# A change to a kernel

A Trainium2 kernel in raw Bass. Each change is traced through the code before it is run; then its result is given, and at the end why.

## The inputs

From the reference program:

~~~python
D_MODEL = 1024
BATCH = 1
SEQ = 512
DEPTH = 1
HG_HEADS = 8
HG_DK = 128
HG_DV = D_MODEL // HG_HEADS
HG_CHUNK = 64
RET_HEADS = 8
RET_DV = D_MODEL // RET_HEADS
RET_DK = RET_DV // 2
RET_CHUNK = 128
ROPE_BASE = 10000.0
EPS = 1e-6
HG_Q = HG_HEADS * HG_DK
HG_V = HG_HEADS * HG_DV
RET_Q = RET_HEADS * RET_DK
RET_V = RET_HEADS * RET_DV
SPLITS = [HG_Q, HG_Q, HG_V, HG_V, RET_Q, RET_Q, RET_V, RET_V, D_MODEL, D_MODEL]
D_IN = sum(SPLITS)
DEPTH_2 = 2
N_A_LAYERS = DEPTH_2 // 2
N_B_LAYERS = DEPTH_2 - N_A_LAYERS
CONV_WIDTH = 31
HEAD_DIM = 64
N_HEADS = D_MODEL // HEAD_DIM
N_KV_HEADS = N_HEADS // 4
GROUP = N_HEADS // N_KV_HEADS
WINDOW = 128
BLOCK = 128
N_BUCKETS = 32
MAX_DISTANCE = 128
D_FF = -(-8 * D_MODEL // (3 * 256)) * 256
NEG_INF = -1e30
_drawn_inputs = setup_inputs
def setup_inputs(seed=0):
    out = dict(first_inputs(seed))
    for name, value in second_inputs(seed + 1).items():
        if name != "x":
            out[name + "_2"] = value
    return out
def setup_inputs(seed=0):
    import zlib
    import numpy as np
    out = dict(_drawn_inputs(seed))
    spreads = {}
    factors = {'norm_g': 3.268,
     'b_ada': 3.12,
     'hg_lb_logits': 7.003,
     'hg_norm_g': 8.0,
     'ret_norm_g': 8.0,
     'conv_b_pw1_2': 3.627,
     'conv_ln_b_2': 3.868,
     'norm_kv_2': 4.274,
     'sinks_2': 8.0}
    for name, (base, spread) in spreads.items():
        noise = np.random.default_rng([zlib.crc32(name.encode()), seed]).standard_normal(out[name].shape)
        drawn = base * np.exp(spread * noise) if base else spread * noise
        out[name] = __import__('jax').numpy.asarray(drawn.astype(out[name].dtype))
    for name, factor in factors.items():
        out[name] = (out[name] * factor).astype(out[name].dtype)
    return out
~~~

## The kernel

This version passes the check below. Parts that the changes do not touch are left out, as marked.

~~~python
from contextlib import ExitStack
import numpy as np
import concourse.bass as bass
from concourse import mybir
F32 = mybir.dt.float32
F32R = mybir.dt.float32r
I32 = mybir.dt.int32
ACT = mybir.ActivationFunctionType
ALU = mybir.AluOpType
AX_X = mybir.AxisListType.X
P = 128
T = 512
D = 1024
KC = D // P
NT = T // P
SLOTS = 4
# ... lines 17 to 19 left out
LEVELS = 7
TINY = 1e-19
RET_DK = 64
TAPS = 31
# ... lines 24 to 26 left out
AH = 16
KVH = 4
HD = 64
BAND = 256
# ... lines 31 to 37 stand in the diff
TAP_GROUP = 8
TAP_GROUPS = -(-TAPS // TAP_GROUP)
PAIR_CHUNKS = 20
def phase_starts():
# ... lines 42 to 47 left out
    at, starts = 0, {}
# ... lines 49 to 53 left out
START, QUADS = phase_starts()
VEC = {}
_at = 0
for _name, _n in (("norm_g", KC), ("b_ada", 3 * KC), ("lb0", KC), ("lb1", KC), ("hg_norm_g", KC),
# ... lines 58 to 60 left out
    VEC[_name] = _at
    _at += _n
# ... lines 63 to 69 stand in the diff
        self.base, self.local, self.i, self.per = 0, 0, None, 0
    def enter(self, i, per):
# ... lines 72 to 75 left out
    def mark(self, ins):
        ins.then_inc(self.sem, 1)
        self.local += 1
        return self.local
    def wait(self, local=None):
        v = self.base + (self.local if local is None else local)
        self.eng.wait_ge(self.sem, v if self.i is None else self.i * self.per + v)
    def done(self, ins):
        self.mark(ins)
        self.wait()
def program(nc, weights, ada_in, c_in, xT, vec_in, sinks_in, rel_in, rot_in, ret_tab, lvl_in, eye_in, tri_in, hot_in, ident_in,
            rel_scratch, outT):
    ctx = ExitStack()
    with ctx:
        def sb(name, shape, dt=F32, where=ctx):
            return where.enter_context(nc.sbuf_tensor(name, shape, dt))
        def sem(name):
            return ctx.enter_context(nc.semaphore(name))
        w_raw = sb("w_raw", [P, SLOTS, D])
        w_hi = sb("w_hi", [P, SLOTS, D], F32R)
        w_lo = sb("w_lo", [P, SLOTS, D], F32R)
# ... lines 97 to 101 left out
        x0 = sb("x0", [P, KC, T], where=xa_mem)
        xa_mem.close()
        xa_hi = sb("xa_hi", [P, KC, T], F32R)
        xa_lo = sb("xa_lo", [P, KC, T], F32R)
        vec = sb("vec", [P, VECS])
        ones = sb("ones", [P, P])
        ident = sb("ident", [P, P])
        eps_col = sb("eps_col", [P, 1])
        mod = sb("mod", [P, 3 * KC])
# ... lines 111 to 114 left out
        rstd = sb("rstd", [P, T])
        hbuf = sb("hbuf", [P, 4, T])
        sink = sb("sink", [P, AH])
        neg_max = sb("neg_max", [P, 2, NT])
        row_max = sb("row_max", [P, 2, NT])
# ... lines 120 to 122 left out
        first = ExitStack()
# ... lines 124 to 126 left out
        lvl_mask = sb("lvl_mask", [P, LEVELS, P // 2], I32, where=first)
        eye_mask = sb("eye_mask", [P, P], I32, where=first)
        lower = sb("lower", [P, KC], where=first)
# ... lines 130 to 137 stand in the diff
        ada_mem.close()
        mixed = sb("mixed", [P, KC, T], where=first)
        kt = sb("kt", [P, LEVELS, T], where=first)
        qt = sb("qt", [P, LEVELS, T // 2], where=first)
# ... lines 142 to 145 left out
        q_far = sb("q_far", [P, 6, P], where=first)
        k_far = sb("k_far", [P, 3, P], where=first)
        val = sb("val", [P, NT, 2, 2 * P], where=first)
        rqk = sb("rqk", [P, 2, T], where=first)
        gates = sb("gates", [P, 4, T], where=first)
        unit = sb("unit", [P, 2, T], where=first)
# ... lines 152 to 158 left out
        bias = sb("bias", [P, AH, BAND], where=second)
# ... lines 160 to 170 left out
        conv = sb("conv", [P, KC, T], where=conv_mem)
# ... lines 172 to 176 left out
        scores = sb("scores", [P, 2, NT, BAND], where=attn_mem)
# ... lines 178 to 183 left out
        gps = ctx.enter_context(nc.psum_tensor("gps", [P, SLOTS, T], F32))
        aps = ctx.enter_context(nc.psum_tensor("aps", [P, 4, T], F32))
        raw_in = [sem(f"raw_in{j}") for j in range(SLOTS)]
        hi_ready = [sem(f"hi_ready{j}") for j in range(SLOTS)]
        lo_ready = [sem(f"lo_ready{j}") for j in range(SLOTS)]
        tile_done = [sem(f"tile_done{j}") for j in range(SLOTS)]
        evicted = [sem(f"evicted{j}") for j in range(SLOTS)]
        bank_full = [sem(f"bank_full{b}") for b in range(4)]
        taken = [sem(f"taken{b}") for b in range(4)]
        act_own = sem("act_own")
        dve_own = sem("dve_own")
# ... lines 195 to 209 stand in the diff
        sq_ready = sem("sq_ready")
        sq_used = sem("sq_used")
# ... lines 212 to 215 left out
        rstd_ready = sem("rstd_ready")
        h_ready = sem("h_ready")
        xh_ready = sem("xh_ready")
        x_ready = sem("x_ready")
# ... lines 220 to 224 left out
        prep_done = sem("prep_done")
        rot_ready = sem("rot_ready")
        passed = sem("passed")
        osq_ready = sem("osq_ready")
        hnorm = sem("hnorm")
        gate_sig = sem("gate_sig")
        gates_used = sem("gates_used")
        mixed_ready = sem("mixed_ready")
        m_hi = sem("m_hi")
        m_lo = sem("m_lo")
        rel_full = sem("rel_full")
# ... lines 236 to 249 left out
        conv_copied = sem("conv_copied")
        conv_done = sem("conv_done")
        conv_sum = sem("conv_sum")
# ... lines 253 to 259 stand in the diff
        pt_full = sem("pt_full")
# ... lines 261 to 270 left out
        def vcol(name, c=0):
            return vec[:, VEC[name] + c:VEC[name] + c + 1]
        def vdyn(name, c):
            return vec[:, bass.ds(c + VEC[name], 1)]
        def diag(at):
            return at[:, :].rearrange("p (t s) -> p t s", s=T + P)[:, :, 0:P]
        def halves(ap, level):
            size = P >> level
            v = ap.rearrange("p (n s) -> p n s", s=size)
            h = size // 2
# ... lines 281 to 286 stand in the diff
        for n in range(7):
# ... lines 288 to 294 stand in the diff
        U_AV = ((13, 14), (28, 29))
        U_NORM = ((15, 16), (30, 31))
        USES = 8
# ... lines 298 to 311 stand in the diff
            sp.wait_ge(out_done, 16 * KC)
        @block.gpsimd
        def _(pool):
            TT = nc.gpsimd.tensor_tensor
            for j in range(SLOTS):
                pool.sem_inc(lo_ready[j], 1)
# ... lines 318 to 324 stand in the diff
                w_low(START["pw1"], j)
            def scale(I, n, c):
                at = bass.ds(c, 1)
                pool.wait_ge(evicted[2 * n + 1], I + 2)
                pool.sem_inc(passed, 1)
                TT(glu[:, at, PAD:], glu[:, at, PAD:], lnv[:, None, :], ALU.mult)
                TT(conv[:, at, :], conv[:, at, :], lnv[:, None, :], ALU.mult).then_inc(scaled, 1)
            def diagonals(g, m):
                k = slice(g * TAP_GROUP, (g + 1) * TAP_GROUP) if isinstance(g, int) else bass.ds(g * TAP_GROUP, TAP_GROUP)
                shape = [P, TAP_GROUP, P]
                for diag, tap in ((diag_hi, tap_hi), (diag_lo, tap_lo)):
                    last = TT(diag[:, k, :], ident[:, None, :].to_broadcast(shape),
# ... lines 337 to 378 left out
            for m in range(1, PE_CONV):
# ... lines 380 to 385 left out
                if m == 1:
# ... lines 387 to 395 stand in the diff
            w_low(START["pw2"], 3)
            with pool.Fori(START["pw2"] + 1, QUADS) as i:
# ... lines 398 to 400 left out
        def _(act):
            own = Steps(act, act_own)
            def w_high(I, j):
                act.wait_ge(raw_in[j], I * 16 + 16)
                act.wait_ge(tile_done[j], I + 1)
                nc.scalar.copy(w_hi[:, j, :], w_raw[:, j, :]).then_inc(hi_ready[j], 1)
            def ahead(I, j):
                if not isinstance(I, int) or I * SLOTS + j + 3 < QUADS * SLOTS:
                    w_high(I + (j + 3) // SLOTS, (j + 3) % SLOTS)
            def full(I, j):
                act.wait_ge(tile_done[j], I + 2)
                return gps[:, j, :]
            def tables():
                nc.scalar.preload_act_table_set(LN)
            def rms_square(n, c, src):
                if c >= 2:
                    act.wait_ge(sum_done, SUMS[n] - KC + c - 1)
                nc.scalar.activation(sq[:, c % 2, :], src, ACT.Square).then_inc(sq_ready, 1)
            def rms_finish(n):
                act.wait_ge(sum_done, SUMS[n])
                own.done(nc.scalar.activation(lnv[:], aps[:, 0, :], ACT.Ln, bias=eps_col[:], scale=1.0 / D))
                nc.scalar.activation(rstd[:], lnv[:], ACT.Exp, scale=-0.5).then_inc(rstd_ready, 1)
            def gain_high(dst, c, gain):
# ... lines 424 to 438 stand in the diff
            nc.scalar.activation(lbt[:, 2:4, :], lbt[:, 0:2, :], ACT.Exp).then_inc(lb_exp, 1)
            act.wait_ge(x_in, 16)
            for c in range(KC):
                rms_square(RMS_MIX, c, x0[:, c, :])
# ... lines 443 to 454 stand in the diff
                def chunk(c):
                    ahead(at(c), c % SLOTS)
                    return full(at(c), c % SLOTS)
# ... lines 458 to 485 left out
                for e in range(2):
                    nc.scalar.activation(forget[:, e, :], chunk(e), ACT.Sigmoid).then_inc(evicted[e], 1)
                act.wait_ge(gates_used, p * 4 + 1)
                for e in range(2):
                    nc.scalar.activation(sq[:, e, :], chunk(2 + e), ACT.Sigmoid).then_inc(q_sig, 1)
# ... lines 491 to 494 left out
                act.dma_start(gates[:], ret_tab[bass.ds(p, 1)].rearrange("a p n t -> p (a n) t")).then_inc(tabs_in, 16)
                ahead(at(4), 0)
# ... lines 497 to 502 stand in the diff
                    ahead(at(c + 1), (c + 1) % SLOTS)
                    for n in range(2):
                        b = gps[:, (c + n) % SLOTS, :]
                        nc.scalar.copy(val[:, 2 * n:2 * n + 2, r, :], b.rearrange("p (t v) -> p t v", t=2))\
# ... lines 507 to 512 stand in the diff
                values(8, 1)
# ... lines 514 to 520 stand in the diff
                            act.wait_ge(gates_used, p * 4 + (1 + e + 1))
                        nc.scalar.activation(sq[:, e, :], b, ACT.Sigmoid).then_inc(gate_sig, 1)
                    else:
                        act.wait_ge(evicted[(c - 2) % SLOTS], at(c - 2) + 2)
                        nc.scalar.activation(sq[:, e, :], b, ACT.Sigmoid).then_inc(evicted[c % SLOTS], 1)
# ... lines 526 to 535 left out
                gate_product(17, 1, True)
# ... lines 537 to 544 stand in the diff
                if c in (0, KC - 1):
                    act.wait_ge(mixed_ready, 2 * PAIRS + (0 if c == 0 else 1))
                nc.scalar.copy(xa_hi[:, c, :], mixed[:, c, :]).then_inc(m_hi, 1)
# ... lines 548 to 550 left out
            nc.scalar.copy(tap_hi[:], taps[:, :, DVE_CONV:]).then_inc(taps_high, 1)
# ... lines 552 to 674 left out
            def attention_exp(c):
                for e in range(2):
                    hh = 2 * c + e
                    act.wait_ge(max_ready, hh + 1)
                    for n in range(NT):
                        s = scores[:, e, n, P if n == 0 else 0:BAND]
                        nc.scalar.activation(s, s, ACT.Exp, bias=neg_max[:, e, n:n + 1],
                                             accum_out=row_sum[:, e, n:n + 1])
# ... lines 683 to 695 left out
        @block.vector
# ... lines 697 to 702 stand in the diff
            for j in range(SLOTS):
                dve.sem_inc(evicted[j], 1)
                dve.sem_inc(taken[j], 1)
# ... lines 706 to 730 stand in the diff
                STT(lo[:, c, :], res[:, c, :], gain(c), hi[:, c, :].bitcast(F32), ALU.mult, ALU.subtract).then_inc(x_ready, 1)
            nc.vector.memset(ones[:], 1.0)
            nc.vector.memset(eps_col[:], EPS).then_inc(made, 1)
            own.done(nc.vector.memset(reset[:], 1.0))
            own.done(nc.vector.memset(reset[:, :].rearrange("p (t s) -> p t s", s=P)[:, :, 0:1], 0.0))
            dve.wait_ge(vec_loaded, 16)
            l0, l1 = (vec[:, VEC[n]:VEC[n] + KC] for n in ("lb0", "lb1"))
# ... lines 738 to 747 stand in the diff
            own.done(TT(lower[:], lbt[:, 2, :], lbt[:, 1, :], ALU.mult))
            own.done(TS(one_minus[:], lower[:], -1.0, 1.0, ALU.mult, ALU.add))
            own.done(TT(conv_gain[:], vec[:, VEC["final_g"]:VEC["final_g"] + KC], vec[:, VEC["norm_mix"]:VEC["norm_mix"] + KC],
# ... lines 751 to 766 stand in the diff
                def at(c):
                    return p * (PAIR_CHUNKS // SLOTS) + (START["pairs"] + c // SLOTS)
                def chunk(c):
                    return full(at(c), c % SLOTS)
                def was_evicted(c):
                    dve.wait_ge(evicted[c % SLOTS], at(c) + 2)
# ... lines 773 to 777 left out
                def exponents(e):
                    x = cum[:, e, :]
                    for level in range(LEVELS):
                        left, right, mid = halves(x, level)
# ... lines 782 to 785 left out
                    TT(hbuf[:, 0, :].rearrange("p (t s) -> p t s", s=P),
                       tiles[:, :, P - 1:P].to_broadcast([P, NT, P]), tiles, ALU.subtract).then_inc(exps_ready, 1)
# ... lines 788 to 798 stand in the diff
                    TT(q_far[:, 3, :], qe[:, 2 * P:3 * P], grow[:, 2 * P:3 * P], ALU.mult)
# ... lines 800 to 807 stand in the diff
                        b = bank(u + n)
                        dve.sem_inc(passed, 1)
                        for m, level in enumerate(levels):
# ... lines 811 to 850 left out
                TS(forget[:], forget[:], TINY, None, ALU.max).then_inc(f_ready, 1)
                for e in range(2):
                    dve.wait_ge(q_sig, p * 2 + (e + 1))
                    TT(q[:, e, :], gps[:, 2 + e, :], sq[:, e, :], ALU.mult).then_inc(evicted[2 + e], 1)
                dve.wait_ge(logf_ready, p + 1)
                for e in range(2):
                    own.mark(nc.vector.tensor_tensor_scan(cum[:, e, :], reset[:], forget[:, e, :], 0.0, ALU.mult, ALU.add))
                own.wait()
                exponents(0)
# ... lines 860 to 865 stand in the diff
                decayed(1)
                dve.wait_ge(tabs_in, p * 16 + 16)
                for n in range(2):
                    was_evicted(6 + n)
                    u = U_ROT + n
                    TT(unit[:, n, :], bank(u), gates[:, 2 * n + 1, :], ALU.mult).then_inc(taken[u % 4], 1)
# ... lines 872 to 882 stand in the diff
                causal(0)
# ... lines 884 to 961 left out
            def convolve(chunks):
# ... lines 963 to 966 left out
                for k in range(TAPS):
                    for n, c in enumerate(chunks):
                        out, src = conv[:, bass.ds(c, 1), :], glu[:, bass.ds(c, 1), k:k + T]
# ... lines 970 to 975 left out
                own.wait()
                dve.sem_inc(conv_done, 1)
# ... lines 978 to 982 left out
            dve.wait_ge(mean_done, 1)
            for c in range(KC):
# ... lines 985 to 991 stand in the diff
                dve.wait_ge(rstd_ready, norm + 1)
                for part, n in enumerate(FF_PARTS):
                    f0 = layer * FF_CHUNKS + sum(FF_PARTS[:part])
                    with dve.Fori(0, n // 2) as i:
                        I = i + START[f"up{layer}{part}"]
                        for m in range(2):
                            h = hbuf[:, 2 * m, :]
                            dve.wait_ge(ff_lo, i * 2 + (f0 + m + 1))
                            TT(sq[:, m, :], full(I, 2 * m), rstd[:], ALU.mult).then_inc(evicted[2 * m], 1)
# ... lines 1001 to 1007 left out
                    if part < len(FF_PARTS) - 1:
                        with dve.Fori(0, KC // SLOTS) as i:
                            for j in range(SLOTS):
                                r = res[:, bass.ds(i * SLOTS + j, 1), :]
                                full(i + START[f"down{layer}{part}"], j)
                                TT(r, gps[:, j:j + 1, :], r, ALU.add).then_inc(evicted[j], 1)
                residual(f"down{layer}{len(FF_PARTS) - 1}", n_next, build=build)
            ffn(0, xa_hi, xa_lo, RMS_FF0, RMS_ATTN, (X_KV, lambda c: vcol("norm_kv", c), xb_hi, xb_lo))
            for c in range(KC):
                gain_low(X_Q, c, lambda c: vcol("norm_mix", KC + c), xa_hi, xa_lo)
# ... lines 1018 to 1024 stand in the diff
                    .then_inc(evicted[c % SLOTS], 1)
            def attention_max(c):
# ... lines 1027 to 1040 stand in the diff
                    dve.wait_ge(exp_ready, hh + 1)
                    own.done(TT(row_max[:, e, :], row_sum[:, e, :], sink_exp[:, e, :], ALU.add))
# ... lines 1043 to 1046 left out
            def attention_low(c):
                dve.wait_ge(o_hi, c + 1)
                TT(xb_lo[:, c, :], gps[:, (c + 3) % SLOTS, :], xb_hi[:, c, :].bitcast(F32), ALU.subtract).then_inc(o_lo, 1)
# ... lines 1050 to 1063 left out
        def _(pe):
# ... lines 1065 to 1070 left out
            def dense(I, j, x, blocks=KC, operand=None, part=None):
# ... lines 1072 to 1074 left out
                for k in range(k0, k1):
# ... lines 1076 to 1080 left out
                    last = mm(gps[:, j, :], w_lo[:, j, w], x[0][:, k, :], start=False, stop=k == blocks - 1)
                if k1 == blocks:
                    last.then_inc(tile_done[j], 1)
            def dense_tokens(I, j, x):
                ready(I, j)
                ready(I, j + 1)
                for t in range(NT):
                    tok = slice(t * P, (t + 1) * P)
                    out = gps[:, j + t // 2, 2 * (t % 2) * P:2 * (t % 2 + 1) * P]
                    for k in range(KC):
                        w = slice(k * P, (k + 1) * P)
                        wh, wl = w_hi[:, j:j + 2, w], w_lo[:, j:j + 2, w]
                        mm(out, x[0][:, k, tok], wh, start=k == 0, stop=False)
# ... lines 1094 to 1106 stand in the diff
            def sum_running(n, double=False, columns=False):
                pe.wait_ge(sq_used, USED[n] + KC - 2)
                pe.wait_ge(sq_ready, KC * n + KC)
                mm(aps[:, 0, :], ones[:], lnv[:], start=True, stop=False)
                last = mm(aps[:, 0, :], ones[:], sq[:, 1, :], start=False, stop=True)
                if double:
                    mm(aps[:, 1, :], ones[:], hbuf[:, 2, :], start=True, stop=False)
                    last = mm(aps[:, 1, :], ones[:], hbuf[:, 1, :], start=False, stop=True)
                if columns:
                    for t in range(NT):
                        tok = slice(t * P, (t + 1) * P)
                        mm(aps[:, 2, t:t + 1], lnv[:, tok], ones[:, 0:1], start=True, stop=False)
                        last = mm(aps[:, 2, t:t + 1], sq[:, 1, tok], ones[:, 0:1], start=False, stop=True)
                last.then_inc(sum_done, 1)
            def x_wait(b):
                return lambda k: pe.wait_ge(x_ready, KC * b + k + 1)
            xa, xb = (xa_hi, xa_lo), (xb_hi, xb_lo)
# ... lines 1124 to 1130 stand in the diff
                    return p * (PAIR_CHUNKS // SLOTS) + (START["pairs"] + c // SLOTS)
                def feature(c):
                    dense(at(c), c % SLOTS, xa, operand=x_wait(X_MIX) if c == 0 else None)
                def bank(u):
                    pe.wait_ge(taken[u % 4], p * USES + (u // 4 + 1))
                    return aps[:, u % 4, :]
# ... lines 1137 to 1145 stand in the diff
                                h = P // 2
                                o = m * T // 2 + t * h
                                last = mm(b[:, o:o + h], kt[:, level, t * P:(t + 1) * P], qt[:, level, t * h:(t + 1) * h],
                                          start=True, stop=True)
                        last.then_inc(bank_full[(u + n) % 4], 1)
                    u += len(LEVEL_BANKS)
                    b = bank(u)
                    for t in range(NT):
# ... lines 1154 to 1159 stand in the diff
                    b = bank(u + 2)
                    mm(b[:, 0:2 * P], k_far[:, 1, :], q_far[:, 3:5, :].rearrange("p n t -> p (n t)"), start=True, stop=True)
                    mm(b[:, 2 * P:3 * P], k_far[:, 2, :], q_far[:, 5, :], start=True, stop=True)\
                        .then_inc(bank_full[(u + 2) % 4], 1)
                def rotate():
                    for n in range(2):
                        u = U_ROT + n
                        pe.wait_ge(evicted[2 + n], at(6 + n) + 2)
                        mm(bank(u), rot[:], rqk[:, n, :], start=True, stop=True).then_inc(bank_full[u % 4], 1)
# ... lines 1169 to 1175 left out
                def attend(e, r):
# ... lines 1177 to 1188 left out
                    for j in range(NT):
                        last = mm(b[:, j * P:], val[:, j, r, e * P:(e + 1) * P], at_x[:, j * (T + P):(j + 1) * T],
                                  start=j == 0, stop=j == NT - 1)
                    last.then_inc(bank_full[u % 4], 1)
                def head_sum(e, r):
                    u = U_NORM[e][r]
                    pe.wait_ge(osq_ready, p * 4 + (2 * e + r + 1))
                    mm(bank(u), ones[:], hbuf[:, 2 + r, :], start=True, stop=True).then_inc(bank_full[u % 4], 1)
# ... lines 1197 to 1199 left out
                feature(6)
                feature(7)
# ... lines 1202 to 1209 stand in the diff
                attend(0, 0)
                feature(14)
# ... lines 1212 to 1242 left out
            for m in range(PE_CONV):
                pe.wait_ge(glu_low, m + 1)
                if m >= 2:
                    pe.wait_ge(conv_copied, m - 1)
                for k in range(TAPS):
                    if k % TAP_GROUP == 0:
                        pe.wait_ge(diag_ready, m * TAP_GROUPS + k // TAP_GROUP + 1)
                    out, src = aps[:, 2 + m % 2, :], slice(k, k + T)
                    mm(out, diag_hi[:, k, :], glu_hi[:, m % 2, src], start=k == 0, stop=False)
                    mm(out, diag_hi[:, k, :], glu_lo[:, m % 2, src], start=False, stop=False)
                    last = mm(out, diag_lo[:, k, :], glu_hi[:, m % 2, src], start=False, stop=k == TAPS - 1)
                    if k == TAPS - 1:
# ... lines 1255 to 1266 stand in the diff
            def ffn(layer_n, b, norm, x, hidden):
                for part, n in enumerate(FF_PARTS):
                    f0 = layer_n * FF_CHUNKS + sum(FF_PARTS[:part])
                    up = f"up{layer_n}{part}"
                    if part == 0:
                        layer_then(up, n // 2, x, x_wait(b), lambda: sum_running(norm))
# ... lines 1273 to 1339 left out
def chunk(w):
    blocks = w.shape[0] // P
    out = np.zeros((P, KC * P), np.float32)
    out[:, :blocks * P] = w.reshape(blocks, P, P).transpose(1, 0, 2).reshape(P, blocks * P)
    return out
# ... lines 1345 to 1347 left out
def weight_stream(w_ada, w_in, w_out, pw1, pw2, w_kv, w_q, w_o, up, down):
    def cols(w, c):
# ... lines 1350 to 1355 stand in the diff
    rv, rz, ga, gb = (5 * KC + n * KC for n in range(4))
    for p in range(PAIRS):
# ... lines 1358 to 1364 stand in the diff
    for c in range(KC):
        out += [cols(pw1, c), cols(pw1, KC + c)]
    out += [cols(pw2, c) for c in range(KC)]
    heads = head_order()
    for layer in range(2):
# ... lines 1370 to 1375 left out
        for n in FF_PARTS:
            for c in range(f, f + n):
                out += [cols(up[layer], c), cols(up[layer], FF_CHUNKS + c)]
            out += [cols(down[layer][f * P:(f + n) * P], c) for c in range(KC)]
            f += n
# ... lines 1381 to 1387 stand in the diff
    inv = (np.float32(1.0) / np.power(np.float32(10000.0), lin)).astype(np.float32)
# ... lines 1389 to 1405 left out
    for level in range(LEVELS):
        size = P >> level
        right = [t for t in range(P) if t % size >= size // 2]
# ... lines 1409 to 1448 left out
    aps = {k: nc.dram_tensor(f"{k}_dram", v.shape, mybir.dt.from_np(v.dtype), kind="ExternalInput").ap()
           for k, v in arrays.items()}
# ... lines 1451 to 1455 left out
~~~

## The check

Each version is built for the chip and then run in the instruction-level simulator with its race detector on. The run must end, and the outputs must be finite and agree with the reference within bounds. A version can fail by a data race, a semaphore race, a deadlock, NaN or inf, wrong values, a read of memory that it has not written, or a refusal by the build. The simulator fills memory that was never written with NaN and refuses most reads of bytes that still belong to an earlier tile.

## Change 1, to the kernel above

~~~diff
--- before.py
+++ after.py
@@ -31,7 +31,6 @@
 REACH = 383
 NEG = -1e30
 ADA_CHUNKS = 2 * KC
-ADA_LOAD = 2
 DVE_CONV = 5
 GLU_LOOP = DVE_CONV // 2
 PE_CONV = KC - DVE_CONV
@@ -63,7 +62,7 @@
 VECS = _at
 CONSTS = 16 * 6
 LN = "natural_log"
-PAIR_STEPS = 21
+PAIR_STEPS = 37
 class Steps:
     def __init__(self, eng, sem):
         self.eng, self.sem = eng, sem
@@ -130,8 +129,7 @@
         one_minus = sb("one_minus", [P, KC], where=first)
         mix_gain = sb("mix_gain", [P, KC], where=first)
         lbt = sb("lbt", [P, 4, KC], where=first)
-        c_act = sb("c_act", [P, KC], where=first)
-        c_pair = sb("c_pair", [P, KC, 2], F32R, where=first)
+        gate_sum = sb("gate_sum", [P, 2], where=first)
         ada_mem = ExitStack()
         ada_w = sb("ada_w", [P, ADA_CHUNKS, D], where=ada_mem)
         c_wide = sb("c_wide", [P, 2, D], where=ada_mem)
@@ -195,15 +193,13 @@
         consts_in = sem("consts_in")
         vec_loaded = sem("vec_loaded")
         c_loaded = sem("c_loaded")
-        ada_loaded = [sem(f"ada_loaded{n}") for n in range(ADA_CHUNKS // ADA_LOAD)]
+        ada_loaded = [sem(f"ada_loaded{n}") for n in range(KC)]
         c_wide_ready = sem("c_wide_ready")
         x_in = sem("x_in")
         tabs_in = sem("tabs_in")
         res_in = sem("res_in")
         hot_in_sem = sem("hot_in_sem")
         made = sem("made")
-        c_sig = sem("c_sig")
-        c_ready = sem("c_ready")
         lb_shift = sem("lb_shift")
         lb_exp = sem("lb_exp")
         mod_ready = sem("mod_ready")
@@ -253,7 +249,6 @@
         mean_done = sem("mean_done")
         center_done = sem("center_done")
         s_full = sem("s_full")
-        s_taken = sem("s_taken")
         max_ready = sem("max_ready")
         exp_ready = sem("exp_ready")
         p_ready = sem("p_ready")
@@ -281,6 +276,7 @@
             return v[:, :, 0:h], v[:, :, h:size], v[:, :, h - 1:h].to_broadcast([P, T // size, h])
         FAR = ((0, 0, 3), (1, 3, 5), (2, 5, 6))
         LEVEL_BANKS = ((0, 1), (2, 3), (4, 5), (6,))
+        PREP_SPLIT = 2
         RMS_MIX, RMS_FIRST, RMS_LN, RMS_FF0, RMS_ATTN, RMS_FF1, RMS_LAST = range(7)
         SUMS = {}
         USED = {}
@@ -288,7 +284,6 @@
             SUMS[n] = SUMS.get(n - 1, 0) + (KC if n in (RMS_MIX, RMS_LN) else 1)
             USED[n] = USED.get(n - 1, 0) + (KC - 2 if n - 1 in (RMS_FIRST, RMS_FF0, RMS_ATTN, RMS_FF1) else 0)
         X_MIX, X_CONV_IN, X_PW2, X_FF0, X_KV, X_Q, X_FF1 = range(7)
-        H_BUILDS = {X_MIX: (RMS_MIX, 0), X_PW2: (RMS_LN, 1)}
         U_LV = (0, 17)
         U_ROT = 7
         U_SC = (9, 24)
@@ -298,14 +293,21 @@
         block = ctx.enter_context(nc.Block())
         @block.sync
         def _(sp):
-            for n in range(ADA_CHUNKS // ADA_LOAD):
-                c = slice(n * ADA_LOAD, (n + 1) * ADA_LOAD)
-                sp.dma_start(ada_w[:, c, :], ada_in[c].rearrange("c p k -> p c k")).then_inc(ada_loaded[n], 16)
-            with sp.Fori(0, QUADS) as i:
+            def load(I, j):
+                sp.dma_start(w_raw[:, j, :], weights[bass.ds(I * SLOTS + j, 1)].rearrange("a p c -> p (a c)"))\
+                  .then_inc(raw_in[j], 16)
+            sp.dma_start(x0[:], xT.rearrange("(k p) t -> p k t", p=P)).then_inc(x_in, 16)
+            for c in range(KC):
+                if c == KC - 2:
+                    load(0, 0)
+                sp.dma_start(ada_w[:, 2 * c:2 * c + 2, :], ada_in[2 * c:2 * c + 2].rearrange("c p k -> p c k"))\
+                  .then_inc(ada_loaded[c], 16)
+            for j in range(1, SLOTS):
+                load(0, j)
+            with sp.Fori(1, QUADS) as i:
                 for j in range(SLOTS):
                     sp.wait_ge(lo_ready[j], i + 1)
-                    sp.dma_start(w_raw[:, j, :], weights[bass.ds(i * SLOTS + j, 1)].rearrange("a p c -> p (a c)"))\
-                      .then_inc(raw_in[j], 16)
+                    load(i, j)
             for c in range(KC):
                 sp.wait_ge(y_ready, c + 1)
                 sp.dma_start(outT[c * P:(c + 1) * P, :], y[:, c, :]).then_inc(out_done, 16)
@@ -318,7 +320,14 @@
             def w_low(I, j):
                 pool.wait_ge(hi_ready[j], I + 1)
                 TT(w_lo[:, j, :], w_raw[:, j, :], w_hi[:, j, :].bitcast(F32), ALU.subtract).then_inc(lo_ready[j], 1)
-            with pool.Fori(0, START["pw1"]) as i:
+            for c in range(KC):
+                if c == KC - 2:
+                    w_low(0, 0)
+                pool.wait_ge(xh_ready, c + 1)
+                TT(xa_lo[:, c, :], hbuf[:, c % 4, :], xa_hi[:, c, :].bitcast(F32), ALU.subtract).then_inc(x_ready, 1)
+            for j in range(1, SLOTS):
+                w_low(0, j)
+            with pool.Fori(1, START["pw1"]) as i:
                 for j in range(SLOTS):
                     w_low(i, j)
             for j in range(3):
@@ -387,9 +396,9 @@
                     low(PE_CONV - 1)
             total = hbuf[:, 3, :]
             pool.wait_ge(conv_done, 1 + GLU_LOOP)
-            for n, c in enumerate((1, 2, 3, 4, DVE_CONV)):
-                if c == DVE_CONV:
-                    pool.wait_ge(conv_copied, 1)
+            for n, c in enumerate(range(1, KC - 1)):
+                if c >= DVE_CONV:
+                    pool.wait_ge(conv_copied, c - DVE_CONV + 1)
                 if n > 0:
                     pool.wait_ge(conv_sum, n)
                 TT(total, conv[:, 0, :] if n == 0 else total, conv[:, c, :], ALU.add).then_inc(conv_sum, 1)
@@ -424,15 +433,12 @@
                 nc.scalar.mul(dst[:, c, :], res[:, c, :], gain(c)).then_inc(xh_ready, 1)
             act.dma_start(vec[:], vec_in).then_inc(vec_loaded, 16)
             act.dma_start(c_wide[:, 0, :], c_in.to_broadcast([P, D])).then_inc(c_loaded, 16)
-            act.dma_start(x0[:], xT.rearrange("(k p) t -> p k t", p=P)).then_inc(x_in, 16)
             act.dma_start(lvl_mask[:], lvl_in.rearrange("p (l c) -> p l c", l=LEVELS)).then_inc(consts_in, 16)
             act.dma_start(eye_mask[:], eye_in).then_inc(consts_in, 16)
             act.dma_start(tri[:], tri_in).then_inc(consts_in, 16)
             act.dma_start(rot[:], rot_in).then_inc(consts_in, 16)
             act.dma_start(ident[:], ident_in).then_inc(consts_in, 16)
             act.dma_start(sink[:], sinks_in.to_broadcast([P, AH])).then_inc(consts_in, 16)
-            act.wait_ge(vec_loaded, 16)
-            nc.scalar.activation(c_act[:], vec[:, VEC["c"]:VEC["c"] + KC], ACT.Sigmoid).then_inc(c_sig, 1)
             act.wait_ge(c_loaded, 16)
             nc.scalar.activation(c_wide[:, 1, :], c_wide[:, 0, :], ACT.Sigmoid).then_inc(c_wide_ready, 1)
             act.wait_ge(lb_shift, 1)
@@ -443,12 +449,12 @@
             tables()
             act.wait_ge(made, 1)
             rms_finish(RMS_MIX)
-            for j in range(3):
-                w_high(0, j)
-            for c in range(KC):
+            for c in range(KC):
+                if c >= KC - 3:
+                    w_high(0, c - (KC - 3))
                 act.wait_ge(h_ready, c + 1)
-                nc.scalar.activation(xa_hi[:, c, :], hbuf[:, c % 4, :], ACT.Identity, bias=mod[:, c:c + 1])\
-                  .then_inc(xh_ready, 1)
+                own.done(nc.scalar.activation(hbuf[:, c % 4, :], hbuf[:, c % 4, :], ACT.Identity, bias=mod[:, c:c + 1]))
+                nc.scalar.copy(xa_hi[:, c, :], hbuf[:, c % 4, :]).then_inc(xh_ready, 1)
             with act.Fori(0, PAIRS) as p:
                 def at(c):
                     return p * (PAIR_CHUNKS // SLOTS) + (START["pairs"] + c // SLOTS)
@@ -497,6 +503,7 @@
                 decays(0)
                 def values(c, r):
                     if c > 4:
+                        act.wait_ge(evicted[3], at(11) + 2)
                         ahead(at(c), c % SLOTS)
                     full(at(c + 1), (c + 1) % SLOTS)
                     act.sem_inc(tile_done[c % SLOTS], 1)
@@ -507,6 +514,8 @@
                           .then_inc(evicted[(c + n) % SLOTS], 1)
                 values(4, 0)
                 for n in range(2):
+                    if n == 1:
+                        act.wait_ge(evicted[2], at(10) + 2)
                     nc.scalar.copy(rqk[:, n, :], chunk(6 + n)).then_inc(evicted[2 + n], 1)
                 far_scores(0)
                 decays(1)
@@ -514,7 +523,7 @@
                 for c in (10, 11):
                     ahead(at(c), c % SLOTS)
                 def gate_product(c, e, first):
-                    b = chunk(c)
+                    b = chunk(c) if c < PAIR_CHUNKS - 1 else full(at(c), c % SLOTS)
                     if first:
                         k = c - 12 if c == 12 or c == 13 else c - 14
                         if c >= 16:
@@ -537,8 +546,10 @@
                 head_square(1, 0)
                 head_square(1, 1)
                 gate_product(18, 0, False)
+                ahead(at(19), 3)
                 tables()
                 head_rstd(1)
+                nc.scalar.preload_act_table(ACT.Sigmoid)
                 gate_product(19, 1, False)
             act.dma_start(res[:], xT.rearrange("(k p) t -> p k t", p=P)).then_inc(res_in, 16)
             for c in range(KC):
@@ -697,6 +708,7 @@
         def _(dve):
             own = Steps(dve, dve_own)
             TT, TS, STT = nc.vector.tensor_tensor, nc.vector.tensor_scalar, nc.vector.scalar_tensor_tensor
+            silu_c = mixed[:, KC - 2:, :].rearrange("p k t -> p (k t)")
             def full(I, j):
                 dve.wait_ge(tile_done[j], I + 2)
                 return gps[:, j, :]
@@ -706,25 +718,16 @@
             dve.sem_inc(gates_used, 1)
             dve.sem_inc(mixed_ready, 1)
             dve.sem_inc(ff_lo, 2)
-            def x_build(b, src, gain, hi, lo, shift=False, through=None):
-                norm, before = H_BUILDS[b]
-                dve.wait_ge(rstd_ready, norm + 1)
+            def x_build(src, gain, hi, lo):
+                dve.wait_ge(rstd_ready, RMS_LN + 1)
                 def h(c):
                     STT(hbuf[:, c % 4, :], src[:, c, :], gain(c), rstd[:], ALU.mult, ALU.mult).then_inc(h_ready, 1)
                 for c in range(3):
                     h(c)
                 for c in range(KC):
-                    dve.wait_ge(xh_ready, KC * b + c + 1)
-                    high = hi[:, c, :].bitcast(F32)
-                    dve.wait_ge(h_ready, KC * before + c + 1)
-                    if through is not None:
-                        TT(lo[:, c, :], through[:, c, :], high, ALU.subtract).then_inc(x_ready, 1)
-                    elif shift:
-                        STT(lo[:, c, :], hbuf[:, c % 4, :], mod[:, c:c + 1], high, ALU.add, ALU.subtract)\
-                            .then_inc(x_ready, 1)
+                    dve.wait_ge(xh_ready, KC * X_PW2 + c + 1)
+                    TT(lo[:, c, :], src[:, c, :], hi[:, c, :].bitcast(F32), ALU.subtract).then_inc(x_ready, 1)
                     if c + 3 < KC:
-                        if c > 0:
-                            dve.wait_ge(x_ready, KC * b + c)
                         h(c + 3)
             def gain_low(b, c, gain, hi, lo):
                 dve.wait_ge(xh_ready, KC * b + c + 1)
@@ -738,10 +741,6 @@
             own.done(TT(lbt[:, 2, :], l0, l1, ALU.max))
             TT(lbt[:, 0, :], l0, lbt[:, 2, :], ALU.subtract)
             TT(lbt[:, 1, :], l1, lbt[:, 2, :], ALU.subtract).then_inc(lb_shift, 1)
-            dve.wait_ge(c_sig, 1)
-            own.done(TT(c_act[:], c_act[:], vec[:, VEC["c"]:VEC["c"] + KC], ALU.mult))
-            own.done(nc.vector.tensor_copy(c_pair[:, :, 0], c_act[:]))
-            TT(c_pair[:, :, 1], c_act[:], c_pair[:, :, 0].bitcast(F32), ALU.subtract).then_inc(c_ready, 1)
             dve.wait_ge(lb_exp, 1)
             own.done(TT(lbt[:, 0, :], lbt[:, 2, :], lbt[:, 3, :], ALU.add))
             own.done(nc.vector.reciprocal(lbt[:, 1, :], lbt[:, 0, :]))
@@ -751,16 +750,20 @@
                         ALU.mult))
             dve.wait_ge(c_wide_ready, 1)
             own.done(TT(c_wide[:, 0, :], c_wide[:, 0, :], c_wide[:, 1, :], ALU.mult))
-            for n in range(ADA_CHUNKS):
-                if n % ADA_LOAD == 0:
-                    dve.wait_ge(ada_loaded[n // ADA_LOAD], 16)
-                c = (n + KC) % ADA_CHUNKS
-                own.mark(nc.vector.tensor_tensor_reduce(
-                    ada_w[:, n, :], ada_w[:, n, :], c_wide[:, 0, :], op0=ALU.mult, op1=ALU.add, scale=1.0,
-                    scalar=vcol("b_ada", c), accum_out=mod[:, c:c + 1]))
-            own.wait()
-            own.done(STT(mix_gain[:], mod[:, KC:2 * KC], 1.0, vec[:, VEC["norm_g"]:VEC["norm_g"] + KC], ALU.add, ALU.mult))
-            x_build(X_MIX, x0, lambda c: mix_gain[:, c:c + 1], xa_hi, xa_lo, shift=True)
+            for c in range(KC):
+                dve.wait_ge(ada_loaded[c], 16)
+                for n, col in ((2 * c, KC + c), (2 * c + 1, c)):
+                    own.mark(nc.vector.tensor_tensor_reduce(
+                        ada_w[:, n, :], ada_w[:, n, :], c_wide[:, 0, :], op0=ALU.mult, op1=ALU.add, scale=1.0,
+                        scalar=vcol("b_ada", col), accum_out=mod[:, col:col + 1]))
+                own.wait()
+                own.done(STT(mix_gain[:, c:c + 1], mod[:, KC + c:KC + c + 1], 1.0, vcol("norm_g", c), ALU.add, ALU.mult))
+                if c == 0:
+                    dve.wait_ge(rstd_ready, RMS_MIX + 1)
+                if c >= 4:
+                    dve.wait_ge(x_ready, c - 3)
+                STT(hbuf[:, c % 4, :], x0[:, c, :], mix_gain[:, c:c + 1], rstd[:], ALU.mult, ALU.mult).then_inc(h_ready, 1)
+            own.done(nc.vector.tensor_copy(silu_c, c_wide[:, 0, :]))
             own.done(nc.vector.memset(at_h[:], 0.0))
             with dve.Fori(0, PAIRS) as p:
                 own.enter(p, PAIR_STEPS)
@@ -788,11 +791,17 @@
                 def decayed(e):
                     dve.wait_ge(decay_ready, p * 2 + (e + 1))
                     qe, ke, grow = q[:, e, :], key[:, e, :], hbuf[:, 1, :]
+                    def keys(l0, l1):
+                        TT(kt[:, l0:l1, :], kt[:, l0:l1, :], ke[:, None, :].to_broadcast([P, l1 - l0, T]), ALU.mult)\
+                            .then_inc(prep_done, 1)
                     for level in range(LEVELS):
                         _, right, _ = halves(qe, level)
                         _, dec, _ = halves(kt[:, level, :], level)
                         h = (P >> level) // 2
-                        last = TT(qt[:, level, :].rearrange("p (n h) -> p n h", h=h), right, dec, ALU.mult)
+                        own.mark(TT(qt[:, level, :].rearrange("p (n h) -> p n h", h=h), right, dec, ALU.mult))
+                    own.wait()
+                    keys(0, PREP_SPLIT)
+                    keys(PREP_SPLIT, LEVELS)
                     TT(k_far[:, :, :], ke[:, 0:3 * P].rearrange("p (t s) -> p t s", s=P),
                        hbuf[:, 0, 0:3 * P].rearrange("p (t s) -> p t s", s=P), ALU.mult)
                     TT(q_far[:, 0, :], qe[:, P:2 * P], grow[:, P:2 * P], ALU.mult)
@@ -800,8 +809,7 @@
                     own.done(TT(q_far[:, 5, :], qe[:, 3 * P:], grow[:, 3 * P:], ALU.mult))
                     TS(q_far[:, 1, :], q_far[:, 3, :], grow[:, 2 * P - 1:2 * P], None, ALU.mult)
                     own.done(TS(q_far[:, 4, :], q_far[:, 5, :], grow[:, 3 * P - 1:3 * P], None, ALU.mult))
-                    TS(q_far[:, 2, :], q_far[:, 4, :], grow[:, 2 * P - 1:2 * P], None, ALU.mult)
-                    TT(kt[:], kt[:], ke[:, None, :].to_broadcast([P, LEVELS, T]), ALU.mult).then_inc(prep_done, 1)
+                    TS(q_far[:, 2, :], q_far[:, 4, :], grow[:, 2 * P - 1:2 * P], None, ALU.mult).then_inc(prep_done, 1)
                 def near_scores(e):
                     u = U_LV[e]
                     for n, levels in enumerate(LEVEL_BANKS):
@@ -860,6 +868,14 @@
                 for e in range(2):
                     was_evicted(2 + e)
                 decayed(0)
+                for e in range(2):
+                    c = 10 + e
+                    dve.wait_ge(raw_in[c % SLOTS], at(c) * 16 + 16)
+                    own.done(nc.vector.tensor_tensor_reduce(
+                        unit[:, :, :].rearrange("p e t -> p (e t)"), w_raw[:, c % SLOTS, :], silu_c, op0=ALU.mult, op1=ALU.add,
+                        scale=1.0, scalar=0.0, accum_out=gate_sum[:, e:e + 1]))
+                    TT(mod[:, bass.ds(p * 2 + (2 * KC + e), 1)], gate_sum[:, e:e + 1], vdyn("b_ada", p * 2 + (2 * KC + e)),
+                       ALU.add).then_inc(evicted[c % SLOTS], 1)
                 near_scores(0)
                 bank(U_LV[0] + 6)
                 exponents(1)
@@ -872,11 +888,6 @@
                     own.done(TT(rqk[:, n, :], rqk[:, n, :], gates[:, 2 * n, :], ALU.mult))
                     was_taken(u)
                     TT(rqk[:, n, :], rqk[:, n, :], unit[:, n, :], ALU.add).then_inc(rot_ready, 1)
-                for e in range(2):
-                    c = 10 + e
-                    b = chunk(c)
-                    TS(mod[:, bass.ds(p * 2 + (2 * KC + e), 1)], b[:, 0:1], b[:, 1:2], vdyn("b_ada", p * 2 + (2 * KC + e)),
-                       ALU.add, ALU.add).then_inc(evicted[c % SLOTS], 1)
                 dve.wait_ge(rot_ready, p * 2 + 2)
                 z_gate(12, 0, 0, "hg_norm_g")
                 z_gate(13, 1, 0, "hg_norm_g")
@@ -985,7 +996,7 @@
                 STT(conv[:, c, :], aps[:, 1, :], -1.0 / D, conv[:, c, :], ALU.mult, ALU.add).then_inc(center_done, 1)
             dve.wait_ge(center_done, KC)
             dve.wait_ge(x_ready, KC * X_PW2)
-            x_build(X_PW2, conv, lambda c: vcol("ln_g", c), xa_hi, xa_lo, through=conv)
+            x_build(conv, lambda c: vcol("ln_g", c), xa_hi, xa_lo)
             ffn_gain = lambda layer: lambda c: vcol("norm_ffn", layer * KC + c)
             residual("pw2", RMS_FF0, shift=lambda c: vcol("b_pw2", c), build=(X_FF0, ffn_gain(0), xb_hi, xb_lo))
             def ffn(layer, hidden_hi, hidden_lo, norm, n_next, build=None):
@@ -1018,7 +1029,6 @@
             dve.wait_ge(rstd_ready, RMS_ATTN + 1)
             for j in range(2):
                 TT(kT[:, j, :], full(START["kv"], j), rstd[:], ALU.mult).then_inc(evicted[j], 1)
-            own.done(nc.vector.memset(scores[:, :, 0, 0:P], NEG))
             dve.wait_ge(bias_in, 16)
             def queries(c):
                 STT(qT[:, c % 2, :], full(START["q"] + c // SLOTS, c % SLOTS), HD ** -0.5, rstd[:], ALU.mult, ALU.mult)\
@@ -1027,14 +1037,15 @@
                 for e in range(2):
                     hh = 2 * c + e
                     dve.wait_ge(s_full, hh + 1)
-                    TT(scores[:, e, 0, P:], aps[:, 2 * e, P:2 * P], bias[:, hh, P:], ALU.add)
-                    TT(scores[:, e, 1, :], aps[:, 2 * e, 2 * P:], bias[:, hh, :], ALU.add)
-                    TT(scores[:, e, 2:4, :], aps[:, 2 * e + 1, :].rearrange("p (n k) -> p n k", n=2),
-                       bias[:, hh:hh + 1, :].to_broadcast([P, 2, BAND]), ALU.add).then_inc(s_taken, 1)
-                    dve.wait_ge(s_taken, hh + 1)
-                    own.done(nc.vector.tensor_reduce(row_max[:, e, :], scores[:, e, :, :], AX_X, ALU.max))
-                    TS(neg_max[:, e, :], row_max[:, e, :], sink[:, hh:hh + 1], -1.0, ALU.max, ALU.mult)\
-                        .then_inc(max_ready, 1)
+                    for n in range(NT):
+                        k = slice(P if n == 0 else 0, BAND)
+                        o = (n % 2) * BAND
+                        last = nc.vector.tensor_tensor_reduce(
+                            scores[:, e, n, k], aps[:, 2 * e + n // 2, o + k.start:o + k.stop], bias[:, hh, k],
+                            op0=ALU.add, op1=ALU.max, scale=1.0, scalar=sink[:, hh:hh + 1],
+                            accum_out=row_max[:, e, n:n + 1])
+                    own.done(last)
+                    TS(neg_max[:, e, :], row_max[:, e, :], -1.0, None, ALU.mult).then_inc(max_ready, 1)
             def attention_probs(c):
                 for e in range(2):
                     hh = 2 * c + e
@@ -1094,13 +1105,9 @@
                         mm(out, x[1][:, k, tok], wh, start=False, stop=False)
                         last = mm(out, x[0][:, k, tok], wl, start=False, stop=k == KC - 1)
                 last.then_inc(tile_done[j + 1], 1)
-            def ada(I, j):
+            def pass_on(I, j):
                 ready(I, j)
-                for k in range(KC):
-                    w = slice(k * P, (k + 1) * P)
-                    mm(gps[:, j, 0:2], w_hi[:, j, w], c_pair[:, k, :], start=k == 0, stop=False)
-                    last = mm(gps[:, j, 0:2], w_lo[:, j, w], c_pair[:, k, :], start=False, stop=k == KC - 1)
-                last.then_inc(tile_done[j], 1)
+                pe.sem_inc(tile_done[j], 1)
             def sum_squares(n, c):
                 pe.wait_ge(sq_ready, KC * n + c + 1)
                 mm(aps[:, 0, :], ones[:], sq[:, c % 2, :], start=c == 0, stop=c == KC - 1).then_inc(sum_done, 1)
@@ -1124,7 +1131,6 @@
             pe.wait_ge(made, 1)
             for c in range(KC):
                 sum_squares(RMS_MIX, c)
-            pe.wait_ge(c_ready, 1)
             pe.wait_ge(consts_in, CONSTS)
             with pe.Fori(0, PAIRS) as p:
                 def at(c):
@@ -1137,9 +1143,10 @@
                 def was_taken(u):
                     pe.wait_ge(taken[u % 4], p * USES + (u // 4 + 2))
                 def hgrn_scores(e):
-                    pe.wait_ge(prep_done, p * 2 + (e + 1))
                     u = U_LV[e]
                     for n, levels in enumerate(LEVEL_BANKS):
+                        if n < 2:
+                            pe.wait_ge(prep_done, p * 6 + (3 * e + n + 1))
                         b = bank(u + n)
                         for m, level in enumerate(levels):
                             for t in range(NT):
@@ -1154,6 +1161,7 @@
                         s = slice(t * P, (t + 1) * P)
                         last = mm(b[:, s], key[:, e, s], q[:, e, s], start=True, stop=True)
                     last.then_inc(bank_full[u % 4], 1)
+                    pe.wait_ge(prep_done, p * 6 + (3 * e + 3))
                     b = bank(u + 1)
                     mm(b[:, 0:3 * P], k_far[:, 0, :], q_far[:, 0:3, :].rearrange("p n t -> p (n t)"), start=True, stop=True)\
                         .then_inc(bank_full[(u + 1) % 4], 1)
@@ -1202,8 +1210,8 @@
                 hgrn_scores(0)
                 dense_tokens(at(8), 0, xa)
                 rotate()
-                ada(at(10), 2)
-                ada(at(11), 3)
+                pass_on(at(10), 2)
+                pass_on(at(11), 3)
                 feature(12)
                 feature(13)
                 ret_scores(0)
@@ -1255,12 +1263,10 @@
                         last.then_inc(conv_full, 1)
                     elif k % TAP_GROUP == TAP_GROUP - 1:
                         last.then_inc(diag_used, 1)
-            pe.wait_ge(conv_sum, DVE_CONV)
+            pe.wait_ge(conv_sum, KC - 2)
             mm(aps[:, 1, :], ones[:], hbuf[:, 3, :], start=True, stop=False)
             pe.wait_ge(conv_copied, PE_CONV)
-            for c in range(DVE_CONV + 1, KC):
-                last = mm(aps[:, 1, :], ones[:], conv[:, c, :], start=False, stop=c == KC - 1)
-            last.then_inc(mean_done, 1)
+            mm(aps[:, 1, :], ones[:], conv[:, KC - 1, :], start=False, stop=True).then_inc(mean_done, 1)
             for c in range(KC):
                 sum_squares(RMS_LN, c)
             layer("pw2", xa, operand=x_wait(X_PW2))
@@ -1350,6 +1356,8 @@
         return w[:, c * P:(c + 1) * P]
     def tokens(w, c):
         return [cols(w, c), cols(w, c + 1)]
+    def turned(w, c):
+        return cols(w, c).T.reshape(P, KC, P).transpose(1, 0, 2).reshape(D, P)
     out = []
     hq, hf, hi, hz = 0, KC, 2 * KC, 3 * KC
     rq, rk = 4 * KC, 4 * KC + KC // 2
@@ -1358,7 +1366,7 @@
         a, b = 2 * p, 2 * p + 1
         out += [cols(w_in, hf + a), cols(w_in, hf + b), cols(w_in, hq + a), cols(w_in, hq + b)]
         out += tokens(w_in, hi + a) + [cols(w_in, rq + p), cols(w_in, rk + p)] + tokens(w_in, rv + a)
-        out += [cols(w_ada, 2 * KC + a), cols(w_ada, 2 * KC + b)]
+        out += [turned(w_ada, 2 * KC + a), turned(w_ada, 2 * KC + b)]
         for z, g in ((hz, ga), (rz, gb)):
             out += [cols(w_in, z + a), cols(w_in, z + b), cols(w_in, g + a), cols(w_in, g + b)]
     out += [cols(w_out, c) for c in range(KC)]
@@ -1381,7 +1389,7 @@
     assert len(out) == QUADS * SLOTS
     return np.stack([chunk(w) for w in out])
 def ada_chunks(w_ada):
-    order = list(range(KC, 2 * KC)) + list(range(KC))
+    order = [n for c in range(KC) for n in (KC + c, c)]
     return np.stack([np.ascontiguousarray(w_ada[:, c * P:(c + 1) * P].T) for c in order])
 def shape_constants():
     lin = np.linspace(0.0, 1.0, RET_DK // 2, dtype=np.float32)
~~~

### Trace

1. The hunks, in order.
- `ADA_LOAD` goes. `PAIR_STEPS` goes from 21 to 37.
- `c_act` and `c_pair` go, `gate_sum` [P,2] comes, and `ada_loaded` has KC semaphores. `c_sig`, `c_ready`, `s_taken` and `H_BUILDS` go.
- SP loads x0, then ada pairs, with `load(0, 0)` inserted, then slots 1 to 3 and quads from 1.
- Pool builds `xa_lo` from `hbuf` and incs `x_ready`. Its conv sum covers chunks 0 to 6.
- ACT writes `hbuf` in place, then `xa_hi`. New waits on `evicted[3]` and `evicted[2]` appear, and the last `ahead` moves.
- DVE: new ada loop, copy of silu(c) into `mixed[:, 6:8]`, three `prep_done` incs per head, gates computed from `w_raw`, fused attention max.
- PE: `ada` becomes `pass_on`. `prep_done` waits become p*6 based. The mean uses one conv chunk.
- Host: gate chunks transposed, ada order interleaved.

2. Is 37 right? The DVE pair loop gains `own.mark(TT(qt...))` seven times in each of two `decayed` calls, which is 14. Two `own.done` calls on the gate reductions are also added. 21+14+2 = 37, so the count holds.

3. `prep_done`. Per head there are 3 incs: `keys(0, 2)`, `keys(2, 7)` and the last `q_far` TS. PE waits 3e+1 for levels 0 and 1, 3e+2 for levels 2 to 6, and 3e+3 before `k_far`/`q_far`. For p=1, e=0 the first wait is 7, and 6 incs precede it. The `qt` writes precede `keys` through `own.wait()`, which also closes the read of kt before it is overwritten. Any other waiter on `prep_done` is in left-out lines.

4. Start-up, c=0: reductions into mod[8] and mod[0], `own.wait()`, mix_gain[0], hbuf[0], `h_ready` 1. ACT adds the shift under `own.done`, copies to xa_hi[0], `xh_ready` 1. Pool subtracts, `x_ready` 1. At c=4, DVE waits `x_ready` 1 before it reuses hbuf[0]. At c=7 it waits 4 for slot 3. Does Pool's `w_low(0, 0)` at c=6 stall it? It needs `hi_ready[0]`, given by ACT at c=5 ahead of its h wait, and `raw_in[0]`, loaded before ada pair 6. There is no cycle. The ada order (8+c, c) agrees with the columns used.

5. `silu_c` bytes: `mixed` begins where `ada_w` began, so chunks 6 and 7 are bytes 12288 to 16384 of it, which is ada_w[3]. The reductions finished at `own.wait()` before the copy. The copy reads `c_wide`, at 65536 and up. ACT's early writes of the pair loop (`forget`) are at offsets that left-out lines decide. The `val` writes come after `decays(0)`, hence after a DVE inc that follows the copy. Nothing printed shows a clash.

6. Operands of the gate: unit viewed as [P,1024], w_raw slot [P,1024], silu_c [P,1024], all in SBUF. `turned` gives in row k*P+r, column i the element w[i-th of block k, r], and `chunk` lays this out so that partition r holds column r over all 1024 inputs. The dot product with c is right. In pair 3, the `mixed` chunks 6 and 7 are written later than the gate.

7. Is w_raw still intact while DVE reads it? SP reloads slot 2 after `lo_ready[2]`, which needs `w_high` of chunk 10. That is issued by `ahead(at(7), 3)`, now behind `act.wait_ge(evicted[2], at(10) + 2)`. For slot 3, `ahead(at(8), 0)` issues chunk 11 and is behind `evicted[3], at(11) + 2`. The data are protected if those counts mean what they say.

8. Do they, and do the other waits on `evicted[2]`? Take p=0 with S = START["pairs"]: at(2)=S, at(6)=S+1, at(10)=S+2. After chunk 2, `evicted[2]` is S+2. Chunk 6 is evicted by ACT, `nc.scalar.copy(rqk[:, n, :], chunk(6 + n)).then_inc(evicted[2 + n], 1)`. Chunk 10 is evicted by DVE, `.then_inc(evicted[c % SLOTS], 1)`. What orders DVE's inc after ACT's? Formerly DVE's `chunk(c)` waited on `tile_done` of chunk 10, which came after PE's `ready`. Now DVE waits only `raw_in[2] >= at(10)*16+16`.

9. That load needs `lo_ready[2]` for chunk 6, hence `w_high` of chunk 6, issued by `ahead(at(3), 3)`, which is long before ACT's copy of chunk 6. The other DVE waits beforehand include `was_evicted(2+e)` and `decay_ready` p*2+1, the latest that ACT gives. ACT gives the latter in `decays(0)`, ahead of `values(4, 0)` and the rqk copies. So DVE's inc for chunk 10 and ACT's for chunk 6 are unordered, and either may take `evicted[2]` to S+3.

10. Who waits for S+3? In the printed lines, PE's rotate: `pe.wait_ge(evicted[2 + n], at(6 + n) + 2)`, which guards the read of rqk[:,0], and DVE's `was_evicted(6 + n)`. PE's can be met by the wrong increment. Slot 3 is sharper. ACT now holds its copy of chunk 7 until `evicted[2]` shows chunk 10, while DVE goes straight from 10 to 11 and incs `evicted[3]`. So the value at(7)+2 may well come from DVE's chunk 11, with rqk[:,1] still unwritten. Does PE have another tie to the copy of chunk 7? `dense_tokens(at(8), 0, xa)` before rotate needs weights 8 and 9. Chunk 9's `w_high` is in `chunk(6)`, before either rqk copy. No tie is found.

11. Could the run deadlock through the new ACT waits? DVE's gate needs only `decayed(0)` and the two loads, whose `w_high` 6 and 7 come before `decays(0)`. It goes on. `pass_on` waits in `ready` and incs `tile_done`, and ACT's `for c in (10,11)` finds it. No cycle.

12. The rest. Conv sum: six incs, chunks 1 to 6, with `conv_copied` 1 and 2 for 5 and 6. PE waits KC-2=6 and adds chunk 7. Attention max: seed is the sink, so row_max is max(sink, scores), then times -1. Columns 0:P of n=0 are no longer written, and the exp skips them. The probability lines and PE's replacement for `s_taken` are left out. The `ahead(at(19), 3)` replaces the one that `chunk` made in `gate_product(19, 1, False)`.

13. Weighing: the counts, start-up chain and arithmetic hold. The fault is on `evicted[2]` and `evicted[3]`: two engines increment with no order between them, and waits for the lower value can be met by the later chunk's increment. It is there in every pair from the first, whatever the timing does to the data. A data race on rqk would be its consequence. The forecast is a semaphore race.

Verdict before the run: it fails with a semaphore race (chance of passing: 17 in 100).

### Result

The version failed with a data race.

~~~text
RaceCondition: Single-core race (core 0)
READ(rqk) without proper synchronization with prior op WRITE(rqk) which is Activation instruction #58, but this READ is only synchronized with Activation instructions through #57.
Prior Instruction I-521 : ACT TensorCopy wait:S[tile_done2]>=R[Activation_tmp_504] out=[dt.float32@rqk_set:[[1024, 128], [1, 512]]] in=[dt.float32@gps_set+1024:[[2048, 128], [1, 512]]]  update:S[evicted2]++1
Current Instruction I-5126 :  PE Matmult wait:S[taken3]>=R[PE_tmp_5007] out=[dt.float32@aps_set+1536:[[2048, 128], [1, 512]]] in=[dt.float32@rqk_set:[[1024, 128], [1, 512]], dt.float32@rot_set:[[128, 128], [1, 128]]] start_tensor_calc=True stop_tensor_calc=True tile_size=(128, 128) tile_position=(0, 0)  update:S[bank_full3]++1
~~~

## Trying a fix

Steps 8 to 10 found this: I-521 is the chunk 6 copy, and I-5126 is `rotate` at n=0, admitted by the DVE increment of `evicted[2]` for chunk 10. The twin is chunks 7 and 11 on `evicted[3]`. DVE must wait for ACT's eviction first.

~~~diff
--- before.py
+++ after.py
@@ -872,4 +872,5 @@
                     c = 10 + e
                     dve.wait_ge(raw_in[c % SLOTS], at(c) * 16 + 16)
+                    was_evicted(6 + e)
                     own.done(nc.vector.tensor_tensor_reduce(
                         unit[:, :, :].rearrange("p e t -> p (e t)"), w_raw[:, c % SLOTS, :], silu_c, op0=ALU.mult, op1=ALU.add,
~~~

Each DVE increment now follows the ACT increment of the same slot, so the lower waits cannot pass early. No cycle appears: ACT's chunk 6 copy needs no gate, and its chunk 7 copy needs only chunk 10's increment. `PAIR_STEPS` stays 37, since a plain wait marks nothing. The main risk is a second fault hidden until now, such as overlap between `silu_c` and a buffer in left-out lines, so passing is likely but not sure. Chance of passing: 77 in 100.

The patched version passed the check.

The pass confirms that both waits close the fault without a deadlock. It does not prove the slot 3 wait alone, and the patched version was not run on a chip. "Needs only chunk 10's increment" is false: the chunk 7 copy also waits on `tile_done[3]`. The bodies of `decays` and of PE's `ready` are left out, so it is the run that shows that there is no cycle. This is a cure, though only the increments needed the order, and the waits also stand ahead of the reductions. The later `was_evicted(6 + n)` is redundant.

## Why change 1 failed

An increment that a wait does not count is safe when it is ordered after the wait or after the increments counted. Before the change, DVE's gate loop stood below both `was_evicted(6 + n)` waits, and its `chunk(c)` waited for `ada`, issued by PE after rotate. The moved gate has neither tie. A chip's engines meet only through semaphores, as the Trainium skill's architecture page says, so PE could multiply stale `rqk` there too.

The trace in hindsight. Steps 8 to 10 found the shared counter and the exposed read, but step 13 forecast a semaphore race and called the data race on `rqk` "its consequence". It assumed, without an argument, that the checker would report the ambiguous increment before the unordered bytes. Step 10's "No tie is found" already says that PE's read lacks order with ACT's write, and that needed weighing against the semaphore report. The printed code alone does not show which report comes first; the message does.

Step 12 speaks of PE's replacement for `s_taken`, but there was no PE wait to replace. The diff removes the semaphore, and the only uses that it removes are DVE's own increment and wait.

Step 8 named only the `tile_done` wait behind PE's `ready`, whose body is left out, as the old protection. The printed lines also show that `ada(at(10), 2)` was issued after `rotate()`, and that DVE's gate loop stood below `was_evicted(6 + n)`. The patched version puts that second tie ahead of each gate again.

To carry over. When a consumer's increment on a per-slot counter is moved earlier or the waits before it are changed, check that it is still ordered after the previous chunk's increment from another engine, or after every wait for the lower value. If neither holds, follow each wait for the lower value to the bytes it guards, and weigh a data race there as well as a semaphore race.
